# A change to a kernel

A Trainium2 kernel in raw Bass. Each change is traced through the code before it is run; then its result is given, and at the end why.

## The inputs

From the reference program:

~~~python
D_MODEL = 1024
BATCH = 1
SEQ = 256
DEPTH = 2
N_MEM = 256
HEAD_DIM = 64
SWA_HEADS = 8
SWA_KV_HEADS = 2
SWA_GROUP = SWA_HEADS // SWA_KV_HEADS
WINDOW = 128
SB_HEADS = 8
SB_BLOCK = 128
HGRN_HEAD_DIM = 128
HGRN_HEADS = D_MODEL // HGRN_HEAD_DIM
HGRN_CHUNK = 32
XA_HEADS = 4
XA_HEAD_DIM = D_MODEL // XA_HEADS
D_FF = 128 * ((8 * D_MODEL // 3 + 127) // 128)
CONV_WIDTH = 3
ROPE_THETA = 10000.0
EPS = 1e-6
N_EVEN = (DEPTH + 1) // 2
N_ODD = DEPTH // 2
SWA_Q_W = SWA_HEADS * HEAD_DIM
SWA_KV_W = SWA_KV_HEADS * HEAD_DIM
SB_W = SB_HEADS * HEAD_DIM
AB_IN = SWA_Q_W + 2 * SWA_KV_W + 3 * SB_W
AB_OUT = SWA_Q_W + SB_W
N_MIXERS = 2
POOL_WINDOWS = (2, 4, 8, 16)
POOL_GROUPS = len(POOL_WINDOWS)
POOL_GROUP_DIM = D_MODEL // POOL_GROUPS
N_HEADS = 16
N_KV_GROUPS = 4
HEADS_PER_GROUP = N_HEADS // N_KV_GROUPS
HEAD_DIM_2 = D_MODEL // N_HEADS
Q_DIM = N_HEADS * HEAD_DIM_2
KV_DIM = N_KV_GROUPS * HEAD_DIM_2
N_BRANCHES = 3
CMP_STRIDE = 16
CMP_BLOCK = 2 * CMP_STRIDE
def setup_inputs(seed=0):
    out = dict(first_inputs(seed))
    for name, value in second_inputs(seed + 1).items():
        if name != "x":
            out[name + "_2"] = value
    return out
def setup_inputs(seed=0):
    import zlib
    import numpy as np
    out = dict(_drawn_inputs(seed))
    spreads = {}
    factors = {'norm_cross': 8.0,
     'norm_mem': 5.31,
     'swa_q_norm': 5.954,
     'swa_k_norm': 7.579,
     'hgrn_o_norm': 3.441,
     'xa_q_norm': 8.0,
     'xa_k_norm': 7.681,
     'nsa_pe_k_2': 23.017,
     'nsa_pe_v_2': 3.737,
     'swa_sinks': 8.0}
    for name, (base, spread) in spreads.items():
        noise = np.random.default_rng([zlib.crc32(name.encode()), seed]).standard_normal(out[name].shape)
        drawn = base * np.exp(spread * noise) if base else spread * noise
        out[name] = __import__('jax').numpy.asarray(drawn.astype(out[name].dtype))
    for name, factor in factors.items():
        out[name] = (out[name] * factor).astype(out[name].dtype)
    return out
~~~

## The kernel

This version passes the check below. Parts that the changes do not touch are left out, as marked.

~~~python
from contextlib import ExitStack
import concourse.bass as bass
import numpy as np
from concourse import mybir
F32 = mybir.dt.float32
F32R = mybir.dt.float32r
I32 = mybir.dt.int32
U32 = mybir.dt.uint32
ALU = mybir.AluOpType
ACT = mybir.ActivationFunctionType
AX = mybir.AxisListType.X
P = 128
# ... lines 13 to 15 left out
BLK = T
SLOT = 16 * P
QUARTERS = 4
BANKS = 3
# ... lines 20 to 24 left out
HALF = MOE_FF // 2
# ... lines 26 to 36 left out
        self.name, self.kind, self.n, self.g, self.e, self.a = name, kind, n, g, e, a
# ... lines 38 to 41 left out
    for layer in range(2):
# ... lines 43 to 51 left out
    for name, kind, n in order:
# ... lines 53 to 61 left out
PHASES, PER_EXPERT, SLOTS = plan()
# ... lines 63 to 84 left out
def build(nc, stream, x_in, mem_in, pos_in, params, consts, stage_consts, w1_in, out):
    ctx = ExitStack()
    with ctx:
# ... lines 88 to 96 left out
        def over(name, first, cols, dt=F32, skip=0):
# ... lines 98 to 113 left out
        zero = sb("zero", P, F32R)
# ... lines 115 to 123 left out
        ps = ctx.enter_context(nc.psum_tensor("ps", [P, 8, 512], F32))
        assert used[0] <= nc.sbuf_base, (used[0], nc.sbuf_base)
        def C(name, a=0, n=None):
            at, size = CONST[name]
            return const[:, at + a:at + (size if n is None else a + n)]
# ... lines 129 to 144 left out
        banks_drained = sem("banks_drained")
# ... lines 146 to 148 left out
        acc_drained = sem("acc_drained")
        dve_step = sem("dve_step")
# ... lines 151 to 164 left out
        rstd_ready = sem("rstd_ready")
# ... lines 166 to 169 left out
        pool_added = sem("pool_added")
# ... lines 171 to 176 left out
        xa_rstd = sem("xa_rstd")
# ... lines 178 to 180 left out
        dup_copied = sem("dup_copied")
# ... lines 182 to 215 left out
        hg_osq = sem("hg_osq")
        hg_gate = sem("hg_gate")
        hg_osum = sem("hg_osum")
        hg_orstd = sem("hg_orstd")
# ... lines 220 to 290 left out
        def place(kind, h):
            return h if kind == "xa" else (h % 2) * 2 + h // 2
        def key_tiles(kind, qt):
            return 1 if kind != "xa" and qt == 0 else 2
# ... lines 295 to 300 left out
        def hi_at(g, odd=0):
            return (g + odd * PER_EXPERT) % DEPTH
# ... lines 303 to 305 left out
        def source_of(g):
            s = g - PHASES["hg_in"].g
            return g + 4 if 0 <= s < 4 else (g - 4 if 4 <= s < 8 else g)
        def expert_pairs(eng, body):
            with eng.Fori(0, EXPERTS // 2) as pair:
                for odd in range(2):
                    body(pair * 2 + odd, odd)
# ... lines 313 to 318 left out
        def _(sp):
# ... lines 320 to 338 left out
            for c in range(QUARTERS):
                sp.wait_ge(x_ready, QUARTERS * 3 + c + 1)
                sp.dma_start(out[:, c * 512:(c + 1) * 512], x[:, c * 512:(c + 1) * 512]).then_inc(out_stored, 16)
            sp.wait_ge(out_stored, 16 * QUARTERS)
        @block.gpsimd
        def _(pool):
            def split_lo(g, e=0, odd=0):
                pool.wait_ge(hi_ready, e * PER_EXPERT + (g + 1))
                nc.gpsimd.tensor_tensor(wlo[g % RAWS][:, :], raw[g % RAWS][:, :], whi[hi_at(g, odd)][:, :].bitcast(F32),
                                        ALU.subtract).then_inc(lo_ready[g % RAWS], 1)
            for ph in PHASES.values():
# ... lines 350 to 354 left out
            with pool.Else():
                def expert(e, odd):
                    for g in range(FIRST + DEPTH, FIRST + DEPTH + PER_EXPERT):
                        split_lo(g, e, odd)
                expert_pairs(pool, expert)
        @block.scalar
        def _(act):
# ... lines 362 to 366 left out
            def split_hi(g, e=0, odd=0):
# ... lines 368 to 370 left out
                nc.scalar.activation(whi[hi_at(g, odd)][:, :], raw[g % RAWS][:, :], ACT.Copy).then_inc(hi_ready, 1)
            def split_phase(name, then=None):
                ph = PHASES[name]
                for s in range(ph.n):
                    split_hi(ph.g + s + DEPTH)
                    if then is not None and s in then:
                        then[s]()
            def load_log_exp():
                act.preload_act_table_set("natural_log_exp_and_others")
            def norm_act(n, count, eps):
                act.wait_ge(sums_ready, n + 1)
                link(nc.scalar.activation(rstd[:, :], ps[:, 7, 0:BLK], ACT.Ln, scale=1.0 / count, bias=eps_ap(eps)))
                nc.scalar.activation(rstd[:, :], rstd[:, :], ACT.Exp, scale=-0.5).then_inc(rstd_ready, 1)
# ... lines 384 to 410 left out
            def ffn_act(layer, conv):
                for i in range(4):
                    ph = PHASES[f"ffn{layer}_{i}"]
# ... lines 414 to 416 left out
                    for s in range(ph.n):
                        if conv:
                            gate = Wc(512 * ((ph.g + s) % BANKS), BLK)
                            act.wait_ge(banks_drained, ph.e + s + 1)
# ... lines 421 to 426 left out
            def silu_gate(ph, s, e=0):
                bank = (ph.g + s) % BANKS
                act.wait_ge(slot_used, e * PER_EXPERT + (ph.g + s + 1))
                act.wait_ge(act_ready, e * (2 * HALF) + (ph.a + s - 2))
                nc.scalar.activation(Wc(512 * bank, BLK), ps[:, bank, 0:BLK], ACT.Silu).then_inc(gate_act, 1)
            def xa_act(layer, before):
                act.wait_ge(h_ready, QUARTERS * (2 + 6 * layer))
                act.dma_start(W(24, 8), mem_in).then_inc(mem_loaded, 16)
                split_phase(before, {1: lambda: norm_act(layer * 4 + 1, D, 1e-6)})
                split_phase(f"kv{layer}", {1: lambda: norm_act(layer * 4 + 2, D, 1e-6)})
                def head_rstd_of(n, block, bank, banks_read):
                    act.wait_ge(xa_sums, 3 * layer + n)
                    r = W(block, 2 * banks_read)
                    link(nc.scalar.activation(r, banks(bank, banks_read), ACT.Ln, scale=1.0 / 256, bias=C("eps6")))
                    nc.scalar.activation(r, r, ACT.Exp, scale=-0.5).then_inc(xa_rstd, 1)
                split_phase(f"q{layer}", {1: lambda: head_rstd_of(1, 46, 4, 2), 2: lambda: head_rstd_of(2, 42, 6, 1),
                                          3: lambda: head_rstd_of(3, 44, 7, 1)})
                softmax_act("xa", XA_U[layer])
# ... lines 445 to 456 left out
            split_phase("ab_in", {3: swa_rstd})
# ... lines 458 to 477 left out
            hg = PHASES["hg_in"]
            def gates_of_f():
                act.wait_ge(banks_drained, hg.e + 4)
# ... lines 481 to 500 left out
            for s in range(hg.n):
                if s >= 8:
                    act.wait_ge(slot_used, hg.g + s + 1)
                    act.wait_ge(banks_drained, hg.e + s)
                    nc.scalar.activation(HG_OUT[s], ps[:, (hg.g + s) % BANKS, :], ACT.Copy).then_inc(banks_drained, 1)
                split_hi(hg.g + s + DEPTH)
# ... lines 507 to 519 left out
            act.wait_ge(banks_drained, hg.e + hg.n)
            nc.scalar.activation(W(24, 8), W(24, 8), ACT.Silu).then_inc(hg_gate, 1)
            load_log_exp()
            for c in range(QUARTERS):
                act.wait_ge(hg_o, c + 1)
                nc.scalar.activation(hf[:, c * 512:(c + 1) * 512], ps[:, c, :], ACT.Square).then_inc(hg_osq, 1)
            for c in range(QUARTERS):
# ... lines 527 to 529 left out
            for c in range(QUARTERS):
                act.wait_ge(act_step, chain[0] - 3 + c)
                nc.scalar.activation(W(8 + 2 * c, 2), W(8 + 2 * c, 2), ACT.Exp, scale=-0.5).then_inc(hg_orstd, 1)
            act.dma_start(stage[:, :], stage_consts[STAGE["pool"]]).then_inc(stage_loaded, 16)
            xa_act(1, "hg_out")
# ... lines 535 to 545 left out
            split_phase("nsa_in", {7: branch_gates})
# ... lines 547 to 555 left out
            split_phase("nsa_out")
# ... lines 557 to 568 left out
            def few_expert(e):
                for part in range(2):
                    gu, down = PHASES[f"moe_gu{part}"], PHASES[f"moe_down{part}"]
                    for s in range(gu.n):
                        bank, j = (gu.g + s) % BANKS, part * HALF + s
# ... lines 574 to 577 left out
                        nc.scalar.activation(Wc(FEW_GATE + P * bank, P), ps[:, bank, 0:P], ACT.Silu).then_inc(gate_act, 1)
# ... lines 579 to 585 left out
            with act.If(few_flag(act)):
                for n, (col, bank, width) in enumerate(((0, 3, 2), (1024, 2, 1), (1536, 7, 1))):
                    act.wait_ge(spread_ps, n + 1)
                    nc.scalar.activation(Wc(FEW_GIVE + col, 512 * width), banks(bank, width), ACT.Copy).then_inc(spread_ready, 1)
# ... lines 590 to 592 left out
            with act.Else():
                def expert(e, odd):
                    for part in range(2):
                        gu, down = PHASES[f"moe_gu{part}"], PHASES[f"moe_down{part}"]
                        for s in range(gu.n):
                            silu_gate(gu, s, e)
                            split_hi(gu.g + s + DEPTH, e, odd)
                        for s in range(down.n):
                            split_hi(down.g + s + DEPTH, e, odd)
# ... lines 602 to 605 left out
        def _(pe):
            mm = nc.tensor.matmul
            def split_mm(out_ap, hi_w, lo_w, hi_x, lo_x, start, stop, **kw):
# ... lines 609 to 620 stand in the diff
                            pe.wait_ge(h_ready, QUARTERS * (h - 1) + c // 2 + 1)
                        w = slice((b * NB + c) * P, (b * NB + c + 1) * P)
# ... lines 623 to 632 stand in the diff
                g = ph.g + s
                hi, lo = whi[hi_at(g, odd)], wlo[g % RAWS]
# ... lines 635 to 643 left out
            def acc_zero(start, stop):
                for b in range(4):
                    last = mm(ps[:, 3 + b, :], zero[:, :], zero[:, :].unsqueeze(1).to_broadcast([P, 4, P]), start=start, stop=stop,
                              skip_group_check=True)
                return last
            def sums_pe(src, bank, wait):
                for b in range(NB):
                    if b % 2 == 0:
                        wait(b // 2)
                    last = mm(ps[:, bank, 0:BLK], C("ones"), src[:, b * BLK:(b + 1) * BLK], start=(b == 0), stop=(b == NB - 1))
# ... lines 654 to 669 stand in the diff
                            acc_zero(True, False)
                        for s in range(ph.n):
                            down_slot(ph, s, a0)
                acc_zero(False, True).then_inc(acc_ready, 1)
            def turn(dst, src):
# ... lines 675 to 686 stand in the diff
                                at = place(kind, h)
                                last = mm(ps[:, at // 2, (at % 2) * 256:(at % 2) * 256 + nk], q, kk[:, 0:nk],
                                          start=(not last_c or kind != "xa"), stop=last_c)
# ... lines 690 to 695 stand in the diff
                            for kt in range(key_tiles(kind, us[step - 2][1])):
                                n = h * 2 + kt
# ... lines 698 to 700 left out
                    if step >= 3:
                        u = u0 + step - 3
# ... lines 703 to 708 stand in the diff
                        bank = 4 + 2 * (o % 2)
                        pt = PT[u % 2]
                        for h in range(4):
                            at = 2 * place(kind, h)
                            if kind == "xa":
                                for eb in range(2):
                                    n = 2 * h + eb
                                    for kt in range(2):
                                        last = mm(ps[:, bank + n // 4, (n % 4) * P:(n % 4 + 1) * P], v_at(g, h, kt, eb),
# ... lines 718 to 720 left out
                            dst = ps[half:half + 64, bank, (h // 2) * P:(h // 2 + 1) * P]
                            fresh = h < 2
                            if cmp is not None and br == 0:
# ... lines 724 to 726 left out
                            for kt in range(kts):
                                last = mm(dst, v_at(g, h, kt, br), pt[:, (at + kt) * P:(at + kt + 1) * P],
                                          start=(fresh and kt == 0 and br == 0), stop=(kt == kts - 1 and br == branches - 1),
# ... lines 730 to 736 stand in the diff
                        for b in range(8):
                            n = tt * 8 + b
                            last = turn(ps[:, 4 + n // 4, (n % 4) * P:(n % 4 + 1) * P], W(8 + b)[:, tt * P:(tt + 1) * P])
                    last.then_inc(v_turned, 1)
                def head_sums_of(squares_at, src, heads, bank):
                    pe.wait_ge(xa_squares, 5 * layer + squares_at)
                    for n in heads:
                        for b in range(2):
                            last = mm(ps[:, bank + n // 2, (n % 2) * 256:(n % 2 + 1) * 256], C("ones"),
                                      src[:, (2 * n + b) * BLK:(2 * n + b + 1) * BLK], start=(b == 0), stop=(b == 1))
                    last.then_inc(xa_sums, 1)
# ... lines 748 to 762 stand in the diff
            def swa_sums():
                pe.wait_ge(head_sq, 1)
# ... lines 765 to 767 left out
            def swa_half_turns():
# ... lines 769 to 772 left out
            def swa_key_copies():
                pe.wait_ge(heads_ready, 1)
# ... lines 775 to 781 stand in the diff
                for b in range(4):
                    last = turn(ps[:, 5 + tt, b * P:(b + 1) * P], W(14 + b)[:, tt * P:(tt + 1) * P])
            last.then_inc(v_turned, 1)
            pe.wait_ge(dup_copied, 1)
# ... lines 786 to 791 left out
            for st in range(6):
                if st < 4:
# ... lines 794 to 798 left out
                            last = mm(ps[:, h, kt * 256:(kt + 1) * 256], W(10 + u)[rows, kt * P:(kt + 1) * P], W(6 + u)[rows, :],
                                      start=True, stop=True)
# ... lines 801 to 806 stand in the diff
                    for h in range(2):
# ... lines 808 to 810 left out
                        last = mm(ps[:, 2 + h, 256:512], C("ge"), hi_t, start=True, stop=True)
# ... lines 812 to 817 stand in the diff
                    for h in range(2):
# ... lines 819 to 821 left out
                    last.then_inc(sb_pv_done, 1)
# ... lines 823 to 829 stand in the diff
                pe.wait_ge(banks_drained, hg.e + 9 + j)
# ... lines 831 to 835 left out
            def hg_scores(k):
                lv, d = HG_ROUNDS[k], HG_D[k % 3]
                pairs = [(0, 1)] if lv == 0 else [(0, 0), (1, 1)]
                if k == 0:
                    pe.wait_ge(hg_kf, 1)
                    pe.wait_ge(banks_drained, hg.e + 8)
# ... lines 842 to 852 left out
            def after_hg_slot(s):
# ... lines 854 to 861 stand in the diff
            V = lambda h, t: hg_values[:, t * 1024 + h * P:t * 1024 + (h + 1) * P]
# ... lines 863 to 869 left out
            for c in range(QUARTERS):
                pe.wait_ge(hg_osq, c + 1)
                for h in range(2):
# ... lines 873 to 887 stand in the diff
                        w = slice(((g * 2 + b) * 2 + c) * P, ((g * 2 + b) * 2 + c + 1) * P)
                        m = slice((2 * g + c) * BLK, (2 * g + c + 1) * BLK)
# ... lines 890 to 898 stand in the diff
                for br in range(2):
# ... lines 900 to 908 left out
            def gates_and_query_turns():
# ... lines 910 to 917 left out
            def hidden_layers():
                pe.wait_ge(gates_ready, 1)
                for br in range(2):
                    for j in range(16):
                        cols = Wc(CMP_COLS[br], CMP_GROUPS * P).rearrange("p (g m) -> p g m", g=CMP_GROUPS)[:, :, j:j + 8 * (NCMP - 1) + 1:8]
# ... lines 923 to 929 stand in the diff
            mm(ps[:, 2, 0:60], R("w2_k", 0, 128), small[:, 160:220], start=True, stop=True)
            for g in range(4):
# ... lines 932 to 939 stand in the diff
                    g, rows = h // 4, slice(64 * (h % 2), 64 * (h % 2) + 64)
# ... lines 941 to 956 left out
            pe.wait_ge(dup_copied, 2)
            pe.wait_ge(v_copied, 4)
            for n in range(4):
                for h in range(8):
                    head = (n // 2) * 8 + h
# ... lines 962 to 967 stand in the diff
                       lambda g, h, br: [W(20 + 4 * br + g)[64 * (h % 2):64 * (h % 2) + 64, :]],
                       lambda g, h, kt, br: Wc(7168 + 512 * br + kt * 256 + g * 64, 64),
# ... lines 970 to 980 stand in the diff
            last.then_inc(logits_ps, 1)
# ... lines 982 to 1003 left out
            def few_gu(gu, s, e, j):
                g, bank = gu.g + s, (gu.g + s) % BANKS
# ... lines 1006 to 1008 left out
                for c in range(NB):
                    at = slice(c * P, (c + 1) * P)
                    last = split_x(ps[:, bank, 0:2 * P].rearrange("p (b n) -> p b n", b=2), hh[:, at], hl[:, at], by_in(whi[hi_at(g, e % 2)])[:, c],
                                   by_in(wlo[g % RAWS])[:, c], start=(c == 0), stop=(c == NB - 1))
                last.then_inc(slot_used, 1)
            def few_turn(gu, s, e, j):
                pe.wait_ge(few_tok, e * (2 * HALF) + (j + BANKS + 1))
                pe.wait_ge(act_ready, e * (2 * HALF) + (PHASES["moe_gu0"].a + j))
                turn(ps[:, 7, 0:P], Wc(FEW_TOK_ACT + P * ((gu.g + s) % BANKS), P)).then_inc(few_turned, 1)
            def few_down(down, s, e, j, opens, closes):
# ... lines 1019 to 1021 left out
                for c in range(2):
                    pe.wait_ge(act_ready, e * (2 * HALF) + (PHASES["moe_gu0"].a + j + 2 * s + c + 1))
# ... lines 1024 to 1028 left out
            def few_spread(e, r, bank):
                give = bass.ds(e * 256 + FEW_GIVE, 256)
                for c in range(4):
                    n = 4 * r + c
                    last = mm(ps[:, bank + c // 2, (c % 2) * 256:(c % 2 + 1) * 256], FEW_Y[:, n * P:(n + 1) * P], work[:, give],
                              start=True, stop=True)
                last.then_inc(spread_out, 1)
            def few_expert(e):
                pe.wait_ge(gathered, e + 1)
                for part in range(2):
                    gu, down = PHASES[f"moe_gu{part}"], PHASES[f"moe_down{part}"]
# ... lines 1040 to 1057 left out
            with pe.If(few_flag(pe)):
# ... lines 1059 to 1062 left out
                for n, (bank, col) in enumerate(SPREAD_AT):
                    last = turn(ps[:, bank, col:col + P], FEW_WEIGHT[:, n * P:(n + 1) * P])
# ... lines 1065 to 1073 left out
            with pe.Else():
# ... lines 1075 to 1079 left out
                pe.wait_ge(h_ready, QUARTERS * 17)
                pe.wait_ge(cw_ready, 1)
                acc_zero(True, False)
                def expert(e, odd):
                    for part in range(2):
                        gu, down = PHASES[f"moe_gu{part}"], PHASES[f"moe_down{part}"]
                        for s in range(gu.n):
                            proj_slot(gu, s, e, odd=odd)
                        for s in range(down.n):
# ... lines 1089 to 1095 stand in the diff
            V = nc.vector
            def step(ins):
# ... lines 1098 to 1104 left out
            def split_lo(g, e=0, odd=0):
                dve.wait_ge(hi_ready, e * PER_EXPERT + (g + 1))
                V.tensor_tensor(wlo[g % RAWS][:, :], raw[g % RAWS][:, :], whi[hi_at(g, odd)][:, :].bitcast(F32),
                                ALU.subtract).then_inc(lo_ready[g % RAWS], 1)
            def drain(ph, s, write):
                dve.wait_ge(slot_used, ph.g + s + 1)
                write((ph.g + s) % BANKS, s).then_inc(banks_drained, 1)
            def proj_copy(name, b0, then=None):
                ph = PHASES[name]
                for s in range(ph.n):
                    drain(ph, s, lambda bank, s: V.tensor_copy(Wc(s * 512 + b0 * BLK, 512), ps[:, bank, :]))
                    if then is not None and s in then:
                        then[s]()
                    split_lo(ph.g + s + AHEAD)
                dve.wait_ge(banks_drained, ph.e + ph.n)
            def proj_add(name, alpha=1.0, square=False, then=None):
                ph = PHASES[name]
                for s in range(ph.n):
                    drain(ph, s, lambda bank, s: V.scalar_tensor_tensor(
                        out=xs(s), in0=xs(s), scalar=alpha, in1=ps[:, bank, :], op0=ALU.mult, op1=ALU.add))
                    if square:
                        dve.wait_ge(banks_drained, ph.e + s + 1)
                        squares(x[:, :], s)
                    if then is not None and s in then:
                        then[s]()
                    split_lo(ph.g + s + AHEAD)
                dve.wait_ge(banks_drained, ph.e + ph.n)
# ... lines 1132 to 1137 left out
            def all_squares(src):
                for c in range(QUARTERS):
                    squares(src, c)
            def staged(*stages):
                done = {}
                for t in range(QUARTERS + len(stages) - 1):
                    for j, stage_of in enumerate(stages):
                        c = t - j
                        if 0 <= c < QUARTERS:
# ... lines 1147 to 1162 left out
            def rms_norm(n, src, gain, at):
                dve.wait_ge(rstd_ready, n + 1)
                staged(scaled(src, gain, at), to_hi(hf), to_lo(hf))
            def norm_ahead(n, src, gain, at):
                dve.wait_ge(rstd_ready, n + 1)
                for c in range(QUARTERS):
                    scaled(src, gain, at)(c)
            def layer_norm(i, g_at, last=False):
# ... lines 1171 to 1176 left out
                dve.wait_ge(rstd_ready, 9 + i)
# ... lines 1178 to 1185 left out
                def hi_of(c):
                    dve.wait_ge(x_ready, QUARTERS * i + c + 1)
                    to_hi(x)(c)
                if last:
                    staged(scale, shift)
                    dve.wait_ge(x_ready, QUARTERS * (i + 1))
                else:
                    staged(scale, shift, hi_of, to_lo(x))
            def softmax_dve(kind, u0, o0, scale, mask, o_blocks):
                us = units(kind)
                branches = 2 if kind == "nsa" else 1
                for st in range(len(us) + 3):
                    if st < len(us):
# ... lines 1199 to 1203 left out
                        if mask is None:
                            V.tensor_scalar(pr, banks(0), scale, None, ALU.mult).then_inc(scores_masked, 1)
                        else:
                            V.scalar_tensor_tensor(out=r3(pr, 4)[:, :, 0:nk], in0=r3(banks(0), 4)[:, :, 0:nk], scalar=scale,
                                                   in1=mask(qt)[:, 0:nk].unsqueeze(1).to_broadcast([P, 4, nk]),
# ... lines 1209 to 1239 left out
            def evacuate(o, blocks, col, bank, width=P):
                b0, n = blocks
                view = lambda t: t[:, :].rearrange("p (b c) -> p b c", b=NB)[:, b0:b0 + n, col:col + width]
                src = banks(bank)[:, 0:n * width].rearrange("p (b c) -> p b c", b=n)
                link(V.tensor_copy(view(hh), src))
                V.tensor_tensor(view(hl), src, view(hh).bitcast(F32), ALU.subtract).then_inc(o_drained, 1)
            def conv_ffn(layer, l, alpha):
                conv = l is not None
                for i in range(4):
                    ph = PHASES[f"ffn{layer}_{i}"]
# ... lines 1250 to 1253 left out
                    first = 0 if i == 0 else HALF
                    for s in range(ph.n):
                        bank = (ph.g + s) % BANKS
                        buf = Wc(512 * bank, 512)
                        f = Wc(1536 + 256 * bank, 256)
                        dve.wait_ge(slot_used, ph.g + s + 1)
                        if conv:
                            for b in range(2):
                                p0 = b * FF + first + s
                                step(V.tensor_scalar(buf[:, b * BLK:(b + 1) * BLK], ps[:, bank, b * BLK:(b + 1) * BLK],
                                                     R("conv_w", l * 132 + 88 + p0), R("conv_b", l * 44 + p0), ALU.mult, ALU.add))
                            sync()
                            for tap in (1, 2):
                                for b in range(2):
                                    p0 = b * FF + first + s
                                    o = buf[:, b * BLK + tap:(b + 1) * BLK]
                                    ins = V.scalar_tensor_tensor(out=o, in0=ps[:, bank, b * BLK:(b + 1) * BLK - tap],
# ... lines 1271 to 1276 left out
                            ins.then_inc(banks_drained, 1)
                            dve.wait_ge(banks_drained, ph.e + s + 1)
                            dve.wait_ge(gate_act, ph.a + s + 1)
                            link(V.tensor_tensor(f, buf[:, 0:BLK], buf[:, BLK:2 * BLK], ALU.mult))
                        else:
                            dve.wait_ge(gate_act, ph.a + s + 1)
                            V.tensor_tensor(f, buf[:, 0:BLK], ps[:, bank, BLK:2 * BLK], ALU.mult).then_inc(banks_drained, 1)
                            dve.wait_ge(banks_drained, ph.e + s + 1)
                        split_act(s, f)
                dve.wait_ge(acc_ready, layer + 1)
                for c in range(QUARTERS + 1):
                    if c < QUARTERS:
                        V.scalar_tensor_tensor(out=xs(c), in0=xs(c), scalar=alpha, in1=ps[:, 3 + c, :], op0=ALU.mult,
                                               op1=ALU.add).then_inc(acc_drained, 1)
                    if layer == 0 and c:
                        dve.wait_ge(acc_drained, c)
                        squares(x, c - 1)
                dve.wait_ge(acc_drained, QUARTERS * (layer + 1))
# ... lines 1295 to 1298 left out
            def xa(layer, before):
# ... lines 1300 to 1303 left out
                proj_add(before, then={0: mem_squares, 2: lambda: norm_ahead(layer * 4 + 1, mem, "norm_mem", layer * 8)})
                sync()
                split_h(hf)
                dve.wait_ge(h_ready, QUARTERS * (3 + 6 * layer))
                all_squares(x)
                proj_copy(f"kv{layer}", 0, {2: lambda: norm_ahead(layer * 4 + 2, x, "norm_cross", layer * 8)})
# ... lines 1310 to 1312 left out
                e0 = PHASES[f"q{layer}"].e
                def query_squares(s):
                    if s == 0:
                        dve.wait_ge(h_ready, QUARTERS * (4 + 6 * layer))
                    dve.wait_ge(banks_drained, e0 + s + 1)
                    V.tensor_tensor(q4(hf, s), W(16 + 2 * s, 2), W(16 + 2 * s, 2), ALU.mult).then_inc(xa_squares, 1)
                def scale_heads(heads, blk, gain, r, after):
                    dve.wait_ge(xa_rstd, 3 * layer + after)
# ... lines 1321 to 1338 left out
                softmax_dve("xa", XA_U[layer], XA_O[layer], 256 ** -0.5, None, lambda g: (0, 8))
                attention_whole(XA_O[layer] + 2)
                proj_add(f"o{layer}", square=True)
            def attention_whole(outputs):
                dve.wait_ge(o_drained, outputs)
                V.memset(small[:, 639:640], 0.0).then_inc(h_ready, QUARTERS)
            def rope(dst, rot_ps, n, cos, sin, tmp):
                wide = lambda t: t.unsqueeze(1).to_broadcast([P, n, t.shape[-1]])
# ... lines 1347 to 1349 left out
            V.memset(zero[:, :].bitcast(F32), 0.0).then_inc(zero_ready, 1)
# ... lines 1351 to 1369 left out
            def swa_squares():
                dve.wait_ge(banks_drained, 3)
# ... lines 1372 to 1382 left out
            def swa_keys_copied():
                dve.wait_ge(dup_ready, 1)
                V.tensor_copy(W(35, 2), ps[:, 3, :]).then_inc(dup_copied, 1)
            proj_copy("ab_in", 0, {2: swa_squares, 4: swa_normed, 6: swa_rope, 8: swa_keys_copied})
# ... lines 1387 to 1392 left out
            for st in range(6):
                if st < 4:
# ... lines 1395 to 1397 left out
                    V.tensor_tensor(r3(PROBS[u % 3], 2), r3(banks(0), 2), stage[:, 512:1024].unsqueeze(1).to_broadcast([P, 2, 512]),
# ... lines 1399 to 1412 left out
            xa(0, "ab_out")
# ... lines 1414 to 1424 left out
            dve.wait_ge(h_ready, QUARTERS * 7)
# ... lines 1426 to 1428 left out
            hg = PHASES["hg_in"]
# ... lines 1430 to 1440 left out
            def decays(k):
# ... lines 1442 to 1446 left out
                if lv == 0:
                    V.tensor_tensor(hg_tiles(d)[:, :, 0, :], hg_tiles(b)[:, :, 0, P - 1:P].to_broadcast([P, 8, P]),
                                    hg_tiles(b)[:, :, 0, :], ALU.subtract).then_inc(hg_d, 1)
                else:
                    half = P >> lv
                    middle = halves(b, half)[:, :, half - 1:half].to_broadcast([P, NB * BLK // (2 * half), half])
# ... lines 1453 to 1455 left out
            def weigh(k):
# ... lines 1457 to 1459 left out
                if lv == 7:
                    dve.wait_ge(banks_drained, hg.e + 8)
# ... lines 1462 to 1466 left out
            def keep(k):
# ... lines 1468 to 1474 left out
                for tt in range(2):
                    ins = V.copy_predicated(HG_A[:, :, 2 * tt, :], mask.unsqueeze(1).to_broadcast([P, 8, P]),
# ... lines 1477 to 1480 left out
            for s in range(hg.n):
                if s < 8:
                    drain(hg, s, lambda bank, s: V.tensor_copy(HG_OUT[s], ps[:, bank, :]))
# ... lines 1484 to 1498 left out
                split_lo(hg.g + s + AHEAD)
# ... lines 1500 to 1504 left out
            def normed(c):
                dve.wait_ge(hg_orstd, c + 1)
                step(V.tensor_tensor(W(16 + 2 * c, 2), W(16 + 2 * c, 2), W(8 + 2 * c, 2), ALU.mult))
            dve.wait_ge(hg_gate, 1)
            for c in range(QUARTERS):
# ... lines 1510 to 1512 left out
            xa(1, "hg_out")
# ... lines 1514 to 1528 left out
            staged(lambda g: step(V.tensor_copy(own(sums[0], g)[:, :, pad:], own(xp, g))),
                   double(0), double(1), double(2), double(3),
                   lambda g: step(V.tensor_tensor(r3(q4(hf, g), 2), own(sums[(g + 1) % 2], g)[:, :, pad:],
                                                  stage[:, g * BLK:(g + 1) * BLK].unsqueeze(1).to_broadcast([P, 2, BLK]), ALU.mult)),
# ... lines 1533 to 1535 left out
            for g in range(4):
                if g < 3:
                    dve.wait_ge(pool_ps, g + 1)
                else:
                    dve.wait_ge(slot_used, PHASES["pool"].g + 1)
# ... lines 1541 to 1543 left out
                ins.then_inc(pool_added if g < 3 else banks_drained, 1)
            dve.wait_ge(pool_added, 3)
            dve.wait_ge(banks_drained, PHASES["pool"].e + 1)
            split_lo(PHASES["pool"].g + AHEAD)
# ... lines 1548 to 1556 left out
            def cmp_columns():
                dve.wait_ge(cmp_dup, 1)
                for br in range(2):
                    for odd in range(2):
                        rows = slice(64 * odd, 64 * odd + 64)
                        ins = V.tensor_copy(Wc(CMP_COLS[br], 512)[rows, :].rearrange("p (g m) -> p g m", g=4),
                                            banks(3 + 2 * br)[rows, :].rearrange("p (g m two) -> p g m two", g=4, two=2)[:, :, :, odd])
                        if (br, odd) != (1, 1):
# ... lines 1565 to 1574 left out
            proj_copy("nsa_in", 0, {1: cmp_clear, 7: cmp_columns, 8: lambda: nsa_rope(range(4), 2)})
# ... lines 1576 to 1588 left out
            for n in range(4):
                odd, qt = n // 2, n % 2
# ... lines 1591 to 1601 left out
            for n in range(4):
                odd, qt = n // 2, n % 2
# ... lines 1604 to 1610 left out
            V.tensor_copy(W(20, 8), banks(0, 4)).then_inc(dup_copied, 1)
# ... lines 1612 to 1655 left out
            with dve.If(few_flag(dve)):
# ... lines 1657 to 1687 left out
                def few_expert(e):
                    for part in range(2):
                        gu, down = PHASES[f"moe_gu{part}"], PHASES[f"moe_down{part}"]
                        for s in range(gu.n):
                            bank, j = (gu.g + s) % BANKS, part * HALF + s
# ... lines 1693 to 1709 left out
                for c in range(QUARTERS):
                    dve.wait_ge(spread_out, 2 * EXPERTS - 1 + c // 2)
                    V.tensor_tensor(xs(c), xs(c), ps[:, (5, 6, 3, 4)[c], :], ALU.add).then_inc(acc_drained, 1)
            with dve.Else():
# ... lines 1714 to 1730 left out
                with dve.Fori(0, EXPERTS) as e:
                    for part in range(2):
                        gu = PHASES[f"moe_gu{part}"]
                        for s in range(gu.n):
                            bank, j = (gu.g + s) % BANKS, part * HALF + s
# ... lines 1736 to 1738 left out
                            V.tensor_tensor(f, Wc(512 * bank, BLK), ps[:, bank, BLK:2 * BLK], ALU.mult).then_inc(banks_drained, 1)
                            dve.wait_ge(banks_drained, e * (2 * HALF) + (gu.e + s + 1))
# ... lines 1741 to 1743 left out
                for c in range(QUARTERS):
                    V.scalar_tensor_tensor(out=xs(c), in0=xs(c), scalar=ALPHA, in1=ps[:, 3 + c, :], op0=ALU.mult,
                                           op1=ALU.add).then_inc(acc_drained, 1)
            dve.wait_ge(acc_drained, QUARTERS * 4)
# ... lines 1748 to 1773 left out
def _constants():
# ... lines 1775 to 1778 left out
    first = (i % 64) < 32
# ... lines 1780 to 1810 left out
    for layer in range(2):
# ... lines 1812 to 1856 left out
~~~

## The check

Each version is built for the chip and then run in the instruction-level simulator with its race detector on. The run must end, and the outputs must be finite and agree with the reference within bounds. A version can fail by a data race, a semaphore race, a deadlock, NaN or inf, wrong values, a read of memory that it has not written, or a refusal by the build. The simulator fills memory that was never written with NaN and refuses most reads of bytes that still belong to an earlier tile.

## Change 1, to the kernel above

~~~diff
--- before.py
+++ after.py
@@ -609,12 +609,19 @@
                 mm(out_ap, hi_w, hi_x, start=start, stop=False, **kw)
                 mm(out_ap, hi_w, lo_x, start=False, stop=False, **kw)
                 return mm(out_ap, lo_w, hi_x, start=False, stop=stop, **kw)
-            def proj_slot(ph, s, e=0, h=None, odd=0):
+            def keep_warm(bank, n):
+                for _ in range(n):
+                    mm(ps[:, bank, 0:BLK], zero[:, :], zero[:, :].unsqueeze(1).to_broadcast([P, 2, P]), start=True, stop=True)
+            def proj_slot(ph, s, e=0, h=None, odd=0, idle=0, norm=None):
                 g, bank = ph.g + s, (ph.g + s) % BANKS
                 hi, lo = whi[hi_at(g, odd)], wlo[g % RAWS]
                 wait_lo(pe, g, e)
                 if ph.e + s > 2:
                     pe.wait_ge(banks_drained, e * (2 * HALF) + (ph.e + s - 2))
+                if norm is not None:
+                    keep_warm(bank, 6)
+                    pe.wait_ge(rstd_ready, norm + 1)
+                keep_warm(bank, idle)
                 for b in range(2):
                     for c in range(NB):
                         if h is not None and s == 0 and b == 0 and c % 2 == 0:
@@ -623,10 +630,10 @@
                         m = slice(c * BLK, (c + 1) * BLK)
                         last = split_mm(ps[:, bank, b * BLK:(b + 1) * BLK], hi[:, w], lo[:, w], hh[:, m], hl[:, m], c == 0, c == NB - 1)
                 last.then_inc(slot_used, 1)
-            def proj_pe(name, h, then=None):
+            def proj_pe(name, h, then=None, idle=0, norm=None):
                 ph = PHASES[name]
                 for s in range(ph.n):
-                    proj_slot(ph, s, h=h)
+                    proj_slot(ph, s, h=h, idle=0 if s else idle, norm=None if s else norm)
                     if then is not None and s in then:
                         then[s]()
             def down_slot(ph, s, a0, e=0, odd=0):
@@ -654,16 +661,18 @@
                 return last
             def norm_pe(n):
                 sums_pe(hf, 7, lambda c: pe.wait_ge(squares_ready, QUARTERS * n + c + 1)).then_inc(sums_ready, 1)
-            def layer_norm_pe(i, wait):
+            def layer_norm_pe(i, wait, idle):
                 sums_pe(x, MEAN_BANK[i], wait).then_inc(mean_ready, 1)
+                keep_warm(7, idle)
                 norm_pe(8 + i)
-            def ffn_pe(layer, h):
+            def ffn_pe(layer, h, norm, idle):
                 at_least(pe, acc_drained, QUARTERS * layer)
                 for i in range(4):
                     ph = PHASES[f"ffn{layer}_{i}"]
                     if ph.kind == "gu":
                         for s in range(ph.n):
-                            proj_slot(ph, s, h=h if i == 0 else None)
+                            first = i == 0 and s == 0
+                            proj_slot(ph, s, h=h if i == 0 else None, idle=idle if first else 0, norm=norm if first else None)
                         a0 = ph.a
                     else:
                         if i == 1:
@@ -675,12 +684,19 @@
                 return nc.tensor.transpose(dst, src, C("ident"))
             def softmax_pe(kind, u0, o0, q_at, k_at, v_at, cmp=None):
                 us = units(kind)
+                def warm(step, n):
+                    if kind != "xa":
+                        keep_warm(7, n)
+                    elif step < 3:
+                        keep_warm(4, 2 * n)
                 branches = 2 if kind == "nsa" else 1
                 for step in range(len(us) + 3):
                     if step < len(us):
                         u = u0 + step
                         g, qt, br = us[step]
                         nk = P * key_tiles(kind, qt)
+                        if step:
+                            warm(step, 4)
                         at_least(pe, scores_masked, u)
                         for h in range(4):
                             for last_c, (q, kk) in zip((False, True) if kind == "xa" else (True,), zip(q_at(g, h, qt), k_at(g, h, br))):
@@ -690,6 +706,7 @@
                         last.then_inc(scores_ready, 1)
                     if 2 <= step <= len(us) + 1:
                         u = u0 + step - 2
+                        warm(step, 4)
                         pe.wait_ge(probs_ready, u + 1)
                         at_least(pe, pt_copied, u)
                         for h in range(4):
@@ -703,6 +720,7 @@
                         g, qt, br = us[step - 3]
                         o = o0 + (step - 3) // branches
                         kts = key_tiles(kind, qt)
+                        warm(step, 4)
                         pe.wait_ge(pt_copied, u + 1)
                         if br == 0:
                             at_least(pe, o_drained, o - 1)
@@ -730,7 +748,7 @@
                                           skip_group_check=True)
                         last.then_inc(pv_done, 1)
             def xa_pe(layer, h):
-                proj_pe(f"kv{layer}", h, {1: lambda: norm_pe(layer * 4 + 2)})
+                proj_pe(f"kv{layer}", h, idle=22, then={1: lambda: norm_pe(layer * 4 + 2)})
                 def turn_values():
                     pe.wait_ge(banks_drained, PHASES[f"kv{layer}"].e + PHASES[f"kv{layer}"].n)
                     for tt in range(2):
@@ -748,15 +766,17 @@
                 def key_sums():
                     pe.wait_ge(v_copied, 2 + layer)
                     head_sums_of(1, W(32, 8), range(4), 4)
-                proj_pe(f"q{layer}", h + 1, {0: turn_values, 1: key_sums,
+                proj_pe(f"q{layer}", h + 1, idle=22, then={0: turn_values, 1: key_sums,
                                              2: lambda: head_sums_of(3, hf, (0, 1), 6),
                                              3: lambda: head_sums_of(5, hf, (2, 3), 6)})
+                pe.wait_ge(xa_rstd, 3 * layer + 3)
+                keep_warm(4, 20)
                 pe.wait_ge(heads_ready, 2 + layer)
                 softmax_pe("xa", XA_U[layer], XA_O[layer],
                            lambda g, h, qt: [W(16 + 2 * h + c)[:, qt * P:(qt + 1) * P] for c in range(2)],
                            lambda g, h, br: [W(2 * h + c) for c in range(2)],
                            lambda g, h, kt, eb: Wc(6144 + kt * 1024 + (2 * h + eb) * P, P))
-                proj_pe(f"o{layer}", h + 2)
+                proj_pe(f"o{layer}", h + 2, idle=16)
             pe.wait_ge(params_loaded, 32)
             pe.wait_ge(zero_ready, 1)
             norm_pe(0)
@@ -775,7 +795,7 @@
                 for g in range(2):
                     last = mm(ps[:, 3, g * 256:(g + 1) * 256], C(f"dup{g}"), W(4), start=True, stop=True)
                 last.then_inc(dup_ready, 1)
-            proj_pe("ab_in", 1, {3: swa_sums, 5: swa_half_turns, 7: swa_key_copies})
+            proj_pe("ab_in", 1, idle=14, norm=0, then={3: swa_sums, 5: swa_half_turns, 7: swa_key_copies})
             pe.wait_ge(banks_drained, PHASES["ab_in"].e + PHASES["ab_in"].n)
             for tt in range(2):
                 turn(ps[:, 4, tt * P:(tt + 1) * P], W(5)[:, tt * P:(tt + 1) * P])
@@ -801,6 +821,7 @@
                     last.then_inc(z_ready, 1)
                 if 1 <= st < 5:
                     u = st - 1
+                    keep_warm(7, 12)
                     pe.wait_ge(sp_ready, u + 1)
                     at_least(pe, d_ready, u)
                     sp_t = SB_T[u % 2]
@@ -812,6 +833,7 @@
                     last.then_inc(cs_ready, 1)
                 if st >= 2:
                     u = st - 2
+                    keep_warm(7, 8)
                     pe.wait_ge(a_ready, u + 1)
                     o = SB_O + u
                     at_least(pe, o_drained, o - 1)
@@ -823,7 +845,8 @@
             proj_pe("ab_out", 2, {1: lambda: norm_pe(1)})
             xa_pe(0, 3)
             norm_pe(3)
-            ffn_pe(0, 6)
+            ffn_pe(0, 6, norm=3, idle=22)
+            keep_warm(7, 10)
             norm_pe(4)
             hg = PHASES["hg_in"]
             def hg_turn_values(j):
@@ -854,8 +877,9 @@
                 hg_scores(s - 7)
                 if 9 <= s <= 12:
                     hg_turn_values(s - 9)
-            proj_pe("hg_in", 7, {s: lambda s=s: after_hg_slot(s) for s in range(7, hg.n)})
+            proj_pe("hg_in", 7, idle=22, norm=4, then={s: lambda s=s: after_hg_slot(s) for s in range(7, hg.n)})
             pe.wait_ge(banks_drained, hg.e + hg.n)
+            keep_warm(0, 10)
             pe.wait_ge(hg_a, len(HG_ROUNDS))
             pe.wait_ge(hg_kept, 4)
             A = lambda h, n: Wc(10240 + h * 384 + n * P, P)
@@ -873,15 +897,18 @@
                     last = mm(ps[:, 4 + c, h * 256:(h + 1) * 256], C("ones"), hf[:, c * 512 + h * 256:c * 512 + (h + 1) * 256],
                               start=True, stop=True)
                 last.then_inc(hg_osum, 1)
-            proj_pe("hg_out", 8, {1: lambda: norm_pe(5)})
+            pe.wait_ge(hg_orstd, QUARTERS)
+            proj_pe("hg_out", 8, idle=16, then={1: lambda: norm_pe(5)})
             xa_pe(1, 9)
             norm_pe(7)
-            ffn_pe(1, 12)
+            ffn_pe(1, 12, norm=7, idle=22)
+            keep_warm(7, 24)
             ph = PHASES["pool"]
             wait_lo(pe, ph.g)
             hi, lo = whi[hi_at(ph.g)], wlo[ph.g % RAWS]
             pe.wait_ge(banks_drained, ph.e)
             for g in range(4):
+                keep_warm(7, 16 if g else 24)
                 pe.wait_ge(h_ready, QUARTERS * 12 + g + 1)
                 for b in range(2):
                     for c in range(2):
@@ -890,9 +917,9 @@
                         last = split_mm(ps[:, g, b * BLK:(b + 1) * BLK], hi[:, w], lo[:, w], hh[:, m], hl[:, m],
                                         c == 0, c == 1)
                 last.then_inc(pool_ps if g < 3 else slot_used, 1)
-            layer_norm_pe(0, lambda c: pe.wait_ge(pool_added, c + 1) if c < 3 else pe.wait_ge(banks_drained, ph.e + 1))
-            ffn_pe(2, 14)
-            layer_norm_pe(1, lambda c: pe.wait_ge(acc_drained, QUARTERS * 2 + c + 1))
+            layer_norm_pe(0, lambda c: pe.wait_ge(pool_added, c + 1) if c < 3 else pe.wait_ge(banks_drained, ph.e + 1), 24)
+            ffn_pe(2, 14, norm=8, idle=32)
+            layer_norm_pe(1, lambda c: pe.wait_ge(acc_drained, QUARTERS * 2 + c + 1), 14)
             e_nsa = PHASES["nsa_in"].e
             def group_copies():
                 pe.wait_ge(banks_drained, e_nsa + 6)
@@ -923,7 +950,7 @@
                         last = mm(ps[:, 7, 128 * br + 128:128 * br + 128 + CMP_GROUPS * NCMP], Wc(8192 + 2048 * br + j * P, P), cols,
                                   start=(j == 0), stop=(j == 15))
                 last.then_inc(cmp_hidden, 1)
-            proj_pe("nsa_in", 15, {6: group_copies, 7: gates_and_query_turns, 8: hidden_layers})
+            proj_pe("nsa_in", 15, idle=32, norm=9, then={6: group_copies, 7: gates_and_query_turns, 8: hidden_layers})
             pe.wait_ge(banks_drained, e_nsa + PHASES["nsa_in"].n)
             half_turns((4, 5))
             pe.wait_ge(cmp_silu, 1)
@@ -932,8 +959,10 @@
                 last = mm(ps[0:NCMP, 2, 64 + g * 64:64 + (g + 1) * 64], small[:, 220 + g * NCMP:220 + (g + 1) * NCMP], R("w2_v", 0, 64),
                           start=True, stop=True)
             last.then_inc(cmp_kv, 1)
+            keep_warm(7, 10)
             pe.wait_ge(cmp_kv_copied, 1)
             mm(ps[:, 3, 0:60], C("rot"), small[:, 288:348], start=True, stop=True).then_inc(cmp_rot, 1)
+            keep_warm(7, 8)
             pe.wait_ge(cmp_roped, 1)
             for qt in range(2):
                 for h in range(16):
@@ -962,6 +991,7 @@
                     last = turn(ps[0:NCMP, 2 * n + h // 4, (h % 4) * P:(h % 4 + 1) * P],
                                 Wc(10240 + ((head % 2) * 16 + (n % 2) * 8 + head // 2) * NCMP, NCMP))
             last.then_inc(cmp_turned, 1)
+            pe.wait_ge(dup_copied, 2)
             pe.wait_ge(cmp_ready, 1)
             softmax_pe("nsa", NSA_U, NSA_O,
                        lambda g, h, qt: [W(2 * g + h // 2)[64 * (h % 2):64 * (h % 2) + 64, qt * P:(qt + 1) * P]],
@@ -970,11 +1000,14 @@
                        cmp=lambda g, h, qt: (rstd[0:NCMP, g * 64:(g + 1) * 64],
                                              Wc(PCT[g // 2] + ((g % 2) * 4 + h) * 256 + qt * P, P)[0:NCMP, :]))
             proj_pe("nsa_out", 16)
-            layer_norm_pe(2, lambda c: pe.wait_ge(banks_drained, PHASES["nsa_out"].e + c + 1))
+            layer_norm_pe(2, lambda c: pe.wait_ge(banks_drained, PHASES["nsa_out"].e + c + 1), 20)
+            pe.wait_ge(rstd_ready, 11)
+            keep_warm(7, 24)
             for b in range(NB):
                 if b % 2 == 0:
                     pe.wait_ge(x_ready, QUARTERS * 2 + b // 2 + 1)
                 mm(ps[0:8, 0, 0:BLK], R("router", b * 8, 8), xb(b), start=(b == 0), stop=(b == NB - 1)).then_inc(logits_t, 1)
+            keep_warm(7, 4)
             pe.wait_ge(logits_kept, 1)
             for tt in range(2):
                 last = nc.tensor.transpose(ps[:, 1, tt * 8:(tt + 1) * 8], W(50)[0:8, tt * P:(tt + 1) * P], C("ident")[0:8, 0:8])
@@ -1089,7 +1122,8 @@
                             down_slot(down, s, gu.a, e, odd)
                 expert_pairs(pe, expert)
                 acc_zero(False, True).then_inc(acc_ready, 1)
-            layer_norm_pe(3, lambda c: pe.wait_ge(acc_drained, QUARTERS * 3 + c + 1))
+            keep_warm(7, 8)
+            layer_norm_pe(3, lambda c: pe.wait_ge(acc_drained, QUARTERS * 3 + c + 1), 20)
         @block.vector
         def _(dve):
             chain, order = [0], [dve_step]
~~~

### Trace

1. The hunks, in order.
- `keep_warm(bank, n)`: n matmuls of `zero` into `ps[:, bank, 0:256]`, `start=True, stop=True`.
- `proj_slot`: 6 warm matmuls, a wait on `rstd_ready`, then `idle` warm matmuls, all in the slot's own bank, ahead of the `h_ready` wait. `proj_pe` and `ffn_pe` pass these on for the first slot only.
- `layer_norm_pe`: warm on bank 7 between the mean and the square sums.
- `softmax_pe`: warm on bank 7 (swa, nsa), or bank 4 at steps 1 and 2 (xa).
- `xa_pe`: idles 22, 22, 16; a wait on `xa_rstd`; warm on bank 4.
- Stick-breaking: bank 7. After ffn 0, around the pool, near the cmp steps, router and layer norms: bank 7. After `hg_in`: bank 0.
- Before `hg_out`: `pe.wait_ge(hg_orstd, QUARTERS)`, idle 16. Before the nsa softmax: `pe.wait_ge(dup_copied, 2)`.

2. Legality. `acc_zero` already feeds `zero` broadcast as [P,4,P] into 512 columns; here [P,2,P] goes into 256 columns, within one 2 KiB bank. `zero` is written under `zero_ready`, and PE waits on that before `norm_pe(0)`, ahead of every warm call. `proj_pe("ab_out", 2, {...})` still binds its dict to `then`, and the three `ffn_pe` calls give the new arguments. For MoE slots `idle` is 0, so nothing is emitted.

3. Do the new waits deadlock? `norm=0,3,4,7,8,9` wait for `rstd_ready` of 1, 4, 5, 8, 9, 10. The same slot then waits on `h_ready`, which DVE raises from data that needed that rstd (`dve.wait_ge(rstd_ready, n + 1)` in `rms_norm`, `9 + i` in `layer_norm`). Each wait was therefore already implied, and the preceding `norm_pe` has been issued. `hg_orstd` 4 needs `hg_osum`, which PE has just issued four times. `xa_rstd` 3·layer+3 precedes `heads_ready`. `dup_copied` 2 repeats a wait PE passed before the turns. No cycle appears.

4. Can warm matmuls destroy an open sum? The Trainium skill's PSUM page says `first_mm` clears the written bits of the whole bank in the quadrants written. The ffn accumulators sit in banks 3 to 6, opened by `acc_zero(True, False)`, while a slot's warm calls stay in banks 0 to 2. Pool outputs use banks 0 to 3 and its warm calls bank 7. None overlap.

5. Bank 7 around the norms. After ffn 0, `keep_warm(7, 10)` overwrites the sums of norm 3. ACT reads them in the `Ln`, linked to the `Exp` that raises `rstd_ready` to 4, and PE waited for 4 in the first ffn slot. The same holds for norm 7 (value 8), norm 8 (9), norm 9 (10) and, before the router, an explicit 11. `MEAN_BANK` is left out; nothing printed puts the mean in bank 7.

6. xa and bank 4. Key sums occupy banks 4 and 5, query sums banks 6 and 7. `pe.wait_ge(xa_rstd, 3 * layer + 3)` covers all three `head_rstd_of` calls, whose `Ln` reads end before the linked `Exp`. Value turns in banks 4 to 7 were covered by `v_copied` in `key_sums`. Warm calls occur at steps 1 and 2, and the first PV write to bank 4 is at step 3. Closed.

7. swa and nsa with bank 7. PV uses `4 + 2 * (o % 2)`, so 4 or 6, with columns up to 256, and scores use banks 0 and 1. Bank 7 is not written by the printed lines of this loop. Before nsa, the turns reach `2 * 3 + 4 // 4` = bank 7; `cmp_ready` precedes the softmax, but its raising line is left out. For stick-breaking the printed banks are 0 to 3, and the PV bank is left out.

8. cmp and MoE. Hidden layers fill bank 7 and `pe.wait_ge(cmp_silu, 1)` precedes `keep_warm(7, 10)`. On the few-token path `few_turn` uses bank 7; `few_down` waits on `act_ready` for those activations, so the reads precede the final `keep_warm(7, 8)`.

9. Attention into `o{layer}`, idle 16. The last PV waited for the last `pt_copied`, which follows `probs_ready` and so the reading of scores. Score banks 0 and 1 are free by then, and the probability transposes have been copied out. Warm in banks 0 to 2 is safe there. For kv, q, ffn and `hg_in` the previous users of the bank are projection slots three back, covered by `banks_drained >= ph.e + s - 2`.

10. `hg_out`, idle 16, is different: the preceding use of banks 0 to 3 was not a projection. The o result stands in `ps[:, c, :]`, c = 0..3, as ACT's `Square` of `ps[:, c, :]` after `hg_o` shows. The warm bank is `g % 3`, so 0, 1 or 2, always one of these. PE's old first write came after `h_ready` for `hg_out`, that is, after DVE had built the normalised h. The new 16 writes come before that wait.

11. Who else reads those banks? `normed(c)` multiplies `W(16 + 2 * c, 2)` by the rstd in `W(8 + 2 * c, 2)`, so `W(16 + 2c)` must hold o times the gate. The printed ACT lines only square o into `hf` and do not copy it, GpSimd cannot reach PSUM, and DVE has a loop over c after `dve.wait_ge(hg_gate, 1)`. A DVE read of banks 0 to 3 there is the natural source; its lines (1510 to 1512) are left out.

12. Do the waits ahead of the warm calls order that read? `hg_osq` proves ACT's squares are done. `hg_orstd` is raised by ACT's `Exp`, fed by `hg_osum` from PE; no printed line makes it depend on that DVE read. `banks_drained` counts `hg_in` slots, all drained earlier. `wait_lo` concerns weights split ahead. So PE can write zeros to the bank while DVE has not read, or is reading, its o quarter. The Trainium skill says a TensorE write and a VectorE read of one bank and quadrant at once collide, and independent engines are ordered only by semaphores.

13. After `hg_in`, `keep_warm(0, 10)` follows `banks_drained >= hg.e + hg.n`, so bank 0's last slot is drained. Closed.

14. Weighing. Most places close on a drain or rstd wait. The weak one is `hg_out`, where the warm write was moved ahead of the only wait known to cover DVE's reading of o. Typical timing may let DVE finish first, but a race detector looks for an order. A left-out edge from DVE into ACT's rstd chain could close it; the unprinted `MEAN_BANK` and stick-breaking banks are lesser risks. The likelier outcome is a race on a PSUM bank 0 to 2 at `hg_out`, with a pass the main alternative.

Verdict before the run: it fails with a data race (chance of passing: 45 in 100).

### Result

The version failed with a data race.

~~~text
PsumBankConflict: PSUM bank conflict (core 0): PE WRITE(ps) and the earlier DVE READ(ps) both use PSUM bank 0, partitions 0-31, and nothing orders them: the earlier instruction is DVE instruction #601 and engine PE is only synchronized with DVE instructions through #600.
Prior Instruction I-30509 : DVE TensorScalarPtr wait:S[hg_osq]>=1 out=[dt.float32@work_79_set+4096:[[13312, 128], [1, 512]]] in=[dt.float32@ps_set:[[4096, 128], [1, 512]], dt.float32@par_73_set+74:[[811, 128], [1, 1]], dt.float32@work_79_set+6144:[[13312, 128], [1, 512]]] op0=AluOpType.mult reverse0=False op1=AluOpType.mult reverse1=False apply_transpose=False is_tensor_scalar_addr=False is_scalar_tensor_tensor=True is_tensor_tensor_scan=False negate_second_output=False  update:S[dve_step]++1
Current Instruction I-9915 :  PE Matmult wait:S[banks_drained]>=65 out=[dt.float32@ps_set:[[4096, 128], [1, 256]]] in=[dt.float32r@zero_75_set:[[128, 128], [0, 2], [1, 128]], dt.float32r@zero_75_set:[[128, 128], [1, 128]]] start_tensor_calc=True stop_tensor_calc=True tile_size=(128, 128) tile_position=(0, 0) 
~~~

## Trying a fix

Steps 10 to 12 found it: DVE #601, I-30509, reads `ps` bank 0 and raises `dve_step`; PE's I-9915, the `zero` matmul of `idle=16`, waits only on `banks_drained` 65. Bank 7 is free after `hg_orstd` 4, so the warm matmuls belong there.

~~~diff
--- before.py
+++ after.py
@@ -899,5 +899,6 @@
                 last.then_inc(hg_osum, 1)
             pe.wait_ge(hg_orstd, QUARTERS)
-            proj_pe("hg_out", 8, idle=16, then={1: lambda: norm_pe(5)})
+            keep_warm(7, 16)
+            proj_pe("hg_out", 8, then={1: lambda: norm_pe(5)})
             xa_pe(1, 9)
             norm_pe(7)
~~~

The 16 warm matmuls move to bank 7, last read by ACT's fourth statistic step, which the fourth `Exp` waits for before raising `hg_orstd` to 4. Bank 0 is again first written after `h_ready`, as in the passing version. `norm_pe(5)` later opens bank 7 afresh. The remaining risk lies in later warm calls that the first fault hid, around the left-out `MEAN_BANK` and the nsa turns. Chance of passing: 84 in 100.

The patched version passed the check.

The pass confirms the cause and, in the simulator, the choice of bank 7; the patched version was not run on a chip. The patch cures the fault and keeps all 16 warm matmuls, now ahead of the slot's own waits too. Besides I-9915's own wait on `banks_drained` 65, PE had passed `pe.wait_ge(hg_orstd, QUARTERS)`; by the message, all its waits together reach only DVE #600. That ACT's fourth statistic step is the last reader of bank 7 rests on left-out lines.

## Why change 1 failed

The deciding rule, from the Trainium skill's PSUM page, is that two engines on one bank and quadrant need an order. Before the change the slot's first write followed `pe.wait_ge(h_ready, ...)`, whose data DVE makes from its product with o. The result on a chip could be wrong: PSUM does not arbitrate, so zeros could replace o, or `PSUM_COLLISION` could be raised.

The trace in hindsight. The verdict was right. Steps 10 to 12 decided it, though step 10 is too broad in "after DVE had built the normalised h": the wait ahead of the first write asks only for the first quarter of h, which is the one made from bank 0.

Step 9 is false in "For kv, q, ffn and `hg_in` the previous users of the bank are projection slots three back": before ffn 2 the user is the pool, which fills banks 0 to 3. The `pool_added` and `banks_drained` waits in `layer_norm_pe(0, ...)` close that place. For `hg_in` the sentence is unproved as well: ffn 0 ends in down slots, which write banks 3 to 6, so the bank's last user is an earlier gate-and-up slot that need not be three back. `norm_pe(4)`, whose squares DVE makes after its last read of those banks, closes that place.

Step 11 inferred the DVE read from left-out lines; the message confirms it. Step 13 rested on left-out banks of `hg_scores` and `hg_turn_values`. The doubts of step 14 about `MEAN_BANK` and the stick-breaking banks are settled for the simulator by the patched version, which leaves those warm calls unchanged.

To carry over. When matmuls are put ahead of a slot's data wait, list the last accesses of every other engine, reads and writes, to that PSUM bank in the quadrants written, and find a wait that is ordered after each, directly or through other semaphores; a semaphore from ACT's chain covers a DVE read of the same bank only if that chain is itself ordered after the read.
